# A change to a kernel

A Trainium2 kernel in raw Bass. Each change is traced through the code before it is run; then its result is given, and at the end why.

## The inputs

From the reference program:

~~~python
D_MODEL = 1024
BATCH = 1
SEQ = 512
DEPTH = 1
DEC_BATCH = 1
DEC_SEQ = 64
PAST_LEN = 512
CHUNK = 64
N_META = 16
RET_HEADS = 4
RET_DK = 64
RET_DV = 128
SWA_HEADS = 8
SWA_KV_HEADS = 2
SWA_HD = 64
WINDOW = 128
ROPE_THETA = 10000.0
N_GROUPS = 4
EXPERTS_PER_GROUP = 8
N_EXPERTS = N_GROUPS * EXPERTS_PER_GROUP
TOP_K_IN_GROUP = 2
EXPERT_FF = 256
EPS = 1e-6
NEG_INF = -1e30
RET_Q = RET_HEADS * RET_DK
RET_V = RET_HEADS * RET_DV
SWA_Q = SWA_HEADS * SWA_HD
SWA_KV = SWA_KV_HEADS * SWA_HD
MIX_WIDTH = RET_V + SWA_Q
IN_WIDTH = 2 * RET_Q + 2 * RET_V + SWA_Q + 2 * SWA_KV
SPLIT_POINTS = (RET_Q, 2 * RET_Q, 2 * RET_Q + RET_V, 2 * RET_Q + 2 * RET_V,
                2 * RET_Q + 2 * RET_V + SWA_Q, 2 * RET_Q + 2 * RET_V + SWA_Q + SWA_KV)
kernel_name = "hymba_retention_swa_hmoe_stream_step"
_drawn_inputs = setup_inputs
def setup_inputs(seed: int = 0) -> dict:
    key = jax.random.key(seed)
    ks = jax.random.split(key, 20)
    def nrm(k, shape, scale):
        return jax.random.normal(k, shape, jnp.float32) * scale
    return {
        "x_prompt": nrm(ks[0], (BATCH, SEQ, D_MODEL), 1.0),
        "x_sample": nrm(ks[1], (DEC_BATCH, DEC_SEQ, D_MODEL), 1.0),
        "cache_ret_state": nrm(ks[2], (DEPTH, DEC_BATCH, RET_HEADS, RET_DK, RET_DV), 0.1),
        "cache_swa_k": nrm(ks[3], (DEPTH, DEC_BATCH, WINDOW, SWA_KV_HEADS, SWA_HD), 1.0),
        "cache_swa_v": nrm(ks[4], (DEPTH, DEC_BATCH, WINDOW, SWA_KV_HEADS, SWA_HD), 1.0),
        "meta_tokens": nrm(ks[5], (N_META, D_MODEL), 1.0),
        "norm1_g": 1.0 + nrm(ks[6], (DEPTH, D_MODEL), 0.01),
        "w_in": nrm(ks[7], (DEPTH, D_MODEL, IN_WIDTH), D_MODEL ** -0.5),
        "q_norm_g": 1.0 + nrm(ks[8], (DEPTH, SWA_HD), 0.01),
        "k_norm_g": 1.0 + nrm(ks[9], (DEPTH, SWA_HD), 0.01),
        "ret_norm_g": 1.0 + nrm(ks[10], (DEPTH, RET_V), 0.01),
        "attn_sinks": nrm(ks[11], (DEPTH, SWA_HEADS), 0.5),
        "w_out": nrm(ks[12], (DEPTH, MIX_WIDTH, D_MODEL), MIX_WIDTH ** -0.5),
        "norm2_g": 1.0 + nrm(ks[13], (DEPTH, D_MODEL), 0.01),
        "w_group": nrm(ks[14], (DEPTH, D_MODEL, N_GROUPS), D_MODEL ** -0.5),
        "w_expert": nrm(ks[15], (DEPTH, D_MODEL, N_EXPERTS), D_MODEL ** -0.5),
        "w_gate": nrm(ks[16], (DEPTH, N_EXPERTS, D_MODEL, EXPERT_FF), D_MODEL ** -0.5),
        "w_up": nrm(ks[17], (DEPTH, N_EXPERTS, D_MODEL, EXPERT_FF), D_MODEL ** -0.5),
        "w_down": nrm(ks[18], (DEPTH, N_EXPERTS, EXPERT_FF, D_MODEL), EXPERT_FF ** -0.5),
    }
def setup_inputs(seed=0):
    import zlib
    import numpy as np
    out = dict(_drawn_inputs(seed))
    spreads = {}
    factors = {'norm1_g': 3.028,
     'q_norm_g': 8.0,
     'k_norm_g': 5.223,
     'ret_norm_g': 2.754,
     'attn_sinks': 8.0,
     'norm2_g': 3.124}
    for name, (base, spread) in spreads.items():
        noise = np.random.default_rng([zlib.crc32(name.encode()), seed]).standard_normal(out[name].shape)
        drawn = base * np.exp(spread * noise) if base else spread * noise
        out[name] = __import__('jax').numpy.asarray(drawn.astype(out[name].dtype))
    for name, factor in factors.items():
        out[name] = (out[name] * factor).astype(out[name].dtype)
    return out
~~~

## The kernel

This version passes the check below. Parts that the changes do not touch are left out, as marked.

~~~python
from contextlib import ExitStack
import numpy as np
import concourse.bass as bass
from concourse import mybir
ALU = mybir.AluOpType
ACT = mybir.ActivationFunctionType
F32 = mybir.dt.float32
F32R = mybir.dt.float32r
I32 = mybir.dt.int32
AX_X = mybir.AxisListType.X
P = 128
D = 1024
KD = D // P
SEQ, DEC, NMETA = 512, 64, 16
T_TOK = SEQ + DEC
T_ALL = T_TOK + NMETA
NT = 5
TAIL = 4
CH = 64
PAST = 512
RH, RDK, RDV = 4, 64, 128
QH, HD = 8, 64
WINDOW = 128
BAND = WINDOW + CH
KEYS = BAND + NMETA
CACHE0 = T_ALL
NG, EPG = 4, 8
NE = NG * EPG
NPAIR = NE // 2
# ... lines 30 to 36 stand in the diff
CAP = 64
LEVELS = T_TOK // CAP
PER_LEVEL = 7
EPS = 1e-6
NEG = -1e30
OFF = 65.0
FAR = 2047.0
C_RQK, C_RV, C_RG, C_SQ, C_SKV = 0, 512, 1024, 1536, 2048
CHUNKS = [(C_SKV, 256), (C_SQ, 512), (C_RQK, 512), (C_RV, 512), (C_RG, 512)]
SKV, SQ, RQK, RV, RG = range(5)
RING = 12
OUT_K = [4, 5, 6, 7, 0, 1, 2, 3]
ORDER = [TAIL, 0, 1, 2, 3]
UNITS = [(t, g, hh) for t in ORDER for g in range(2) for hh in range(2)]
RUNITS = [(t, par) for t in ORDER for par in range(2)]
OUT0 = len(CHUNKS)
OUT1 = OUT0 + 1
NJ = NT * (OUT0 + 2)
SIDES = 6
DEEP = 3
ENTRIES = [(SKV, q) for q in range(4)] + [(c, k) for c in range(1, OUT0 + 2) for k in range(KD)]
ENTRY = {e: i for i, e in enumerate(ENTRIES)}
def job_of(c, t):
    return NT * c + ORDER.index(t)
# ... lines 61 to 69 left out
def plan():
    lots = halves()
    at = {x: n for n, x in enumerate(lots)}
    before = [[] for _ in range(len(lots) + 8)]
    after = [[] for _ in range(len(lots) + 8)]
    behind = [[] for _ in range(len(lots) + 8)]
    def done(c, t):
# ... lines 77 to 88 left out
    for c in range(OUT0 + 2):
        for t in ORDER if c > SKV else ORDER[2:]:
            after[done(c, t)].append(("evict", c, t))
    for c in range(2, OUT0 + 2):
        first = at[c - 1, ORDER[0], 0]
        for k in range(KD):
            s = first + (k + 1 if k < 4 else 8 + (k - 4) // 2)
            after[s] += weights(ENTRY[c, k])
    for i, t in enumerate(ORDER):
        after[done(SKV, ORDER[max(i, 2)])].append(("sums", SKV, t))
    s = done(SKV, ORDER[-1])
# ... lines 100 to 104 left out
    for t in ORDER:
        s = done(SQ, t)
# ... lines 107 to 109 left out
        behind[done(RQK, t)].append(("post", RQK, t))
    u0 = done(SQ, ORDER[0]) + 3
# ... lines 112 to 122 left out
    for i, t in enumerate(ORDER):
        after[r0 - 2 + i if i < 2 else r0 - 1 + 2 * i].append(("rT", t))
        after[done(RG, t)].append(("gate", t))
# ... lines 126 to 133 left out
    for n in range(2):
        for i, t in enumerate(ORDER):
            s = done(OUT0 + n, t)
# ... lines 137 to 187 left out
    step = np.stack([p, np.where(p < DEC, p, p - DEC)], 0)[..., None] + 1.0
# ... lines 189 to 199 left out
def root_steps(eng, step, x, tmp, out=None):
# ... lines 201 to 213 left out
def stream_step(nc, consts, x_prompt, x_sample, cache_ret_state, cache_swa_k, cache_swa_v,
# ... lines 215 to 227 left out
    with ExitStack() as ctx:
        def sb(name, shape, dt=F32):
            return ctx.enter_context(nc.sbuf_tensor(name, shape, dt))
        def sem(name):
            return ctx.enter_context(nc.semaphore(name))
# ... lines 233 to 240 left out
        with nc.sbuf_tensor("x_sb", [P, NT, D], F32) as x_sb:
# ... lines 242 to 247 left out
        g1T = sb("g1T", [P, KD])
        g2_both = sb("g2_both", [P, 2, KD])
# ... lines 250 to 253 left out
        w_router = sb("w_router", [P, KD, NG + NE])
        small = sb("small", [P, 160])
# ... lines 256 to 273 left out
        def sba(name, shape, dt=F32):
            return attn.enter_context(nc.sbuf_tensor(name, shape, dt))
# ... lines 276 to 294 left out
        ret_aT = sba("ret_aT", [P, DEEP, 2, P])
        o_rows = sba("o_rows", [P, DEEP, 2, P])
        part_r = sba("part_r", [P, DEEP, 2, P])
        part = rv[:, 0:2, :].rearrange("p a (j n) -> p a j n", j=4)
        xT_hi_b = sba("xT_hi_b", [P, 4, T_ALL], F32R)
        xT_lo_b = sba("xT_lo_b", [P, 4, T_ALL], F32R)
        xT_hi_a = sba("xT_hi_a", [P, 4, T_ALL], F32R)
        xT_lo_a = sba("xT_lo_a", [P, 4, T_ALL], F32R)
        xT_hi, xT_lo = (xT_hi_a, xT_hi_b), (xT_lo_a, xT_lo_b)
        mix_hi = sba("mix_hi", [P, 4, T_TOK], F32R)
        mix_lo = sba("mix_lo", [P, 4, T_TOK], F32R)
        w_hi = sba("w_hi", [P, RING, 512], F32R)
        with nc.sbuf_tensor("w_raw", [P, RING, 512], F32) as w_raw:
            pass
        w_lo = sba("w_lo", [P, RING, 512], F32R)
        attn.close()
        xgT = sb("xgT", [P, 2, KD, P])
        xg_flat = xgT[:, :, :, :].rearrange("p u k n -> p (u k n)")
        hnT = xg_flat[:, 0:12 * P].rearrange("p (b j n) -> p b j n", b=DEEP, j=4)
        xsq = xg_flat[:, 12 * P:16 * P]
        logits = sb("logits", [P, NT, NG + NE])
        r4 = sb("r4", [P, NT, NG])
        r4b = sb("r4b", [P, NT, NG])
# ... lines 318 to 328 stand in the diff
        with nc.sbuf_tensor("row_oh", [P, 2 * NT, P], F32R) as row_oh:
            pass
        y_sb = sb("y_sb", [P, 2, D])
        actv = sb("actv", [P, FF])
        actT = sb("actT", [P, 2, P])
        def gu_unit(p, e):
            return (0 if p == 0 else 6 * p - 2 if p < LAST else 6 * p) + 2 * e
        def gu_at(p, e, m):
            return 2 * m + e if p == 0 else gu_unit(p, e) + m
        def dn_unit(p, e):
            return (6 * p + 8 if p < LAST - 1 else 6 * p + 4) + e
        def units(i, n):
            i %= NUNIT
            return w_moe_a[:, i:i + n, :] if i < UNITS_A else w_moe_b[:, i - UNITS_A:i - UNITS_A + n, :]
        tmp_k = glu_flat[:, 0:2 * NT * NE].rearrange("p (k t e) -> p k t e", k=2, t=NT)
        r32 = glu_flat[:, 2 * NT * NE:3 * NT * NE].rearrange("p (t g e) -> p t g e", t=NT, g=NG)
        rank1 = actv[:, 0:NT * NE].rearrange("p (t e) -> p t e", t=NT)
        oh_e = actT[:, :, :].rearrange("p a n -> p (a n)")[:, 0:2 * NT * EPG].rearrange(
            "p (k t e) -> p k t e", k=2, t=NT)
        chosen = sb("chosen", [P, NT + 1, NE], F32R)
        el = sb("el", [P, NT, EPG])
        el2 = sb("el2", [P, NT, EPG])
        cand = sb("cand", [P, NT, EPG])
        oh = sb("oh", [P, 2, NT, NE])
        pair_wr = oh[:, :, :, :].rearrange("p k t e -> p (k t) e")
        rank_k, row_k, row_l = small[:, 60:70], small[:, 70:80], small[:, 80:90]
        lvl_a, lvl_b, level0 = small[:, 130:140], small[:, 140:150], small[:, 150:151]
        pair_dst = sb("pair_dst", [P, 2 * NT, 2 * NPAIR], F32R)
        wr_k = sb("wr_k", [P, 2, NT, 2])
        idx = sb("idx", [P, 2 * NPAIR], I32)
        idx_now = sb("idx_now", [P, 2, 1], I32)
        wr = sb("wr", [P, 2, NPAIR])
        wr_now = sb("wr_now", [P, 2, 1])
# ... lines 362 to 364 left out
        def y_tok(t, k):
            n = 2 * t + k
            return units(YTOK_UNIT + n // 2, 1)[:, 0, n % 2 * D:n % 2 * D + D]
        banks = ctx.enter_context(nc.psum_tensor("banks", [P, 8, 512], F32))
        acc2, sideA = banks[:, 0:2, :], banks[:, 2:8, :]
        acc, side = banks[:, 0:NT, :], banks[:, NT:8, :]
        side3 = side[:, 2, :]
        found = acc[:, NT - 1, :]
# ... lines 373 to 460 left out
        e_exp = sem("e_exp")
        e_act = sem("e_act")
        aT_ps = sem("aT_ps")
        aT_ev = sem("aT_ev")
        y_ps = sem("y_ps")
        y_ev = sem("y_ev")
        y_out = [sem(f"y_out{u}") for u in range(2)]
        L_idx = sem("L_idx")
        L_col = sem("L_col")
        L_w = sem("L_w")
        L_xg = sem("L_xg")
        L_xt = sem("L_xt")
        L_xe = sem("L_xe")
        L_gu = sem("L_gu")
        L_ex = sem("L_ex")
        L_act = sem("L_act")
        L_at = sem("L_at")
        L_ae = sem("L_ae")
        L_y = sem("L_y")
        L_ye = sem("L_ye")
        L_out = sem("L_out")
        L_step = sem("L_step")
        glu_step = sem("glu_step")
        L_oh = sem("L_oh")
# ... lines 485 to 490 stand in the diff
        yl_hi = sem("yl_hi")
        yl_lo = sem("yl_lo")
        oh_fin = sem("oh_fin")
        fin_ps = sem("fin_ps")
        fin_out = sem("fin_out")
        st_out = sem("st_out")
        kv_out = sem("kv_out")
        STEPS = plan()
        def evicted(j):
            c, i = divmod(j, NT)
            if c < RG:
                return acc_free, j + 1
            return (gate_ev, i + 1) if c == RG else (x2_add, j - NT * OUT0 + 1)
        nth = {}
        for kind in {x[0] for x in STEPS}:
            for i, x in enumerate(y for y in STEPS if y[0] == kind):
                nth[x[:-1]] = i + 1
        st_nth = {}
        for x in STEPS:
            if x[0] in ("meta_state", "ro"):
                st_nth[x[:-1]] = len(st_nth) + 1
        block = ctx.enter_context(nc.Block())
        @block.sync
        def _(sp):
# ... lines 515 to 539 left out
            def load_gu_of(p, e):
                for m, v in enumerate((gate_v, up_v)):
                    sp.dma_start(units(gu_at(p, e, m), 1)[:, 0, :], v[2 * p + e]).then_inc(gu_in[p % 4], 16)
# ... lines 543 to 545 left out
            def load_dn(p):
                for e in range(2):
                    sp.dma_start(units(dn_unit(p, e), 1)[:, 0, :], down_v[2 * p + e]).then_inc(dn_in[p % 4], 16)
# ... lines 549 to 552 left out
            sp.dma_start(g1T[:, :], norm1_g.rearrange("o (p k) -> p (o k)", k=KD)).then_inc(id_in, 16)
# ... lines 554 to 561 left out
            for k in range(KD):
                load_weights(SQ, k)
            for c in (RQK, RV, RG):
                for k in range(KD):
# ... lines 566 to 575 left out
            for k in range(4, KD):
# ... lines 577 to 584 left out
            for k in range(4, KD):
                load_weights(OUT1, k)
            load_gu(1)
            load_dn(0)
            sp.wait_ge(acc_done, NJ)
            load_gu(2)
            load_dn(1)
            for p in range(3, LAST):
                for e in range(2):
                    if p > 3:
                        sp.wait_ge(gu_ps, p - 2)
                    elif e:
                        sp.wait_ge(gate_ps, 1)
                    load_gu_of(p, e)
                if p > 3:
                    sp.wait_ge(y_ps, p - 3)
                else:
                    sp.wait_ge(gu_ps, 1)
                load_dn(p - 1)
            sp.wait_ge(gu_ps, LAST - 2)
            load_dn(LAST - 1)
            load_gu_of(LAST, 0)
            sp.wait_ge(y_ps, LAST - 3)
            load_gu_of(LAST, 1)
            sp.wait_ge(gu_ps, LAST - 1)
            load_dn(LAST)
# ... lines 611 to 624 stand in the diff
            for u in range(2):
                sp.wait_ge(y_out[u], YOUT[u])
            for t in range(NT):
                n = out_rows(t)
                for k in range(2):
                    row0 = k * T_TOK + P * t
                    sp.dma_start(y_tok(t, k)[0:n, :], y_d[row0:row0 + n, :]).then_inc(yg_in[t], 16)
            yp = y_prompt.rearrange("o (t p) d -> p (o t) d", p=P)
            ys = y_sample.rearrange("o s d -> (o s) d")
            for t in range(NT):
                sp.wait_ge(y_fin, t + 1)
                if t < TAIL:
                    sp.dma_start(yp[:, t, :], x_sb[:, t, :]).then_inc(fin_out, 16)
                else:
                    sp.dma_start(ys, x_sb[0:DEC, t, :]).then_inc(fin_out, 16)
            sp.wait_ge(fin_out, 16 * NT)
        @block.gpsimd
        def _(pool):
            rt = w_router[:, :, :]
            def alone():
                pool.sem_inc(pool_pass, 1)
            pool.dma_start(g2_both[:, :, :], norm2_g).then_inc(g_in, 16)
            pool.dma_start(retgT[:, :], ret_norm_g).then_inc(g_in, 16)
# ... lines 648 to 652 left out
            def step(ins):
                ins.then_inc(root_step, 1)
                steps[0] += 1
                pool.wait_ge(root_step, steps[0])
            def low(e, b):
                s = e % RING
                pool.wait_ge(hi_done, nth["hi", e])
                nc.gpsimd.tensor_tensor(w_lo[:, s, :], w_raw[:, s, :], w_hi[:, s, :].bitcast(F32), ALU.subtract
# ... lines 661 to 692 left out
            def scatter(p):
                u = p % 2
                pool.wait_ge(y_ev, p + 1)
                pool.indirect_dma_start(out=y_d, out_offset=bass.IndirectOffsetOnAxis(
                                            ap=idx[:, NPAIR + p:NPAIR + p + 1], axis=0),
# ... lines 698 to 705 left out
            for p in range(LAST):
                if p + 4 < NPAIR:
# ... lines 708 to 711 left out
            with pool.If(n_most > CAP):
                pool.wait_ge(xg_ps, NPAIR)
                with pool.Fori(1, LEVELS) as lv:
                    pool.wait_ge(L_idx, lv)
                    alone()
                    with pool.Fori(0, NPAIR) as p:
                        it = (lv - 1) * NPAIR + p
                        pool.wait_ge(L_xt, it + 1)
                        alone()
                        nc.gpsimd.tensor_copy(idx_now[:, 0, :], idx[:, bass.ds(p, 1)]).then_inc(L_col, 1)
                        nc.gpsimd.tensor_copy(idx_now[:, 1, :], idx[:, bass.ds(p + NPAIR, 1)]).then_inc(L_col, 1)
                        pool.wait_ge(L_col, it * 2 + 2)
# ... lines 724 to 727 left out
                        pool.wait_ge(L_ye, it + 2)
# ... lines 729 to 733 left out
                        pool.wait_ge(L_out, it * 16 + 16)
                        pool.sem_inc(L_done, 1)
        @block.tensor
        def _(pe):
# ... lines 738 to 742 left out
            def xT(t, half, b):
# ... lines 744 to 749 left out
                xv = x_sb[0:R, t, :].rearrange("p (q k) -> p k q", k=KD)
# ... lines 751 to 755 left out
            def job(c, t, half, b):
# ... lines 757 to 773 left out
                for kk in range(4 * half, 4 * half + 4):
# ... lines 775 to 785 left out
                    for q, (a, w) in enumerate(((a_hi, wh), (a_hi, wl), (a_lo, wh))):
                        l = mm(acc2[0:R, j % 2, 0:width], a[:, P * t:P * t + R], w, start=(kk == 0 and q == 0),
                               stop=(kk == KD - 1 and q == 2))
# ... lines 789 to 963 left out
            def find_rows(c, table, oh_rows, half=None):
                for j in range(2 * NT):
                    if half is not None and j % NT == 0:
                        pe.wait_ge(half, j // NT + 1)
                    l = mm(found[:, c:c + 2 * NPAIR], oh_rows[:, j, :], table[:, j, :], start=(j == 0),
# ... lines 969 to 972 left out
            def rows_T(u, into=side):
                gv = xg[:, u, :].rearrange("p (q k) -> p k q", k=KD)
                for k in range(KD):
                    l = nc.tensor.transpose(into[:, k // 4, (k % 4) * P:(k % 4) * P + P], gv[:, k, :], ident)
                return l
            def gate_up(u, at_e, xu):
                for k in range(KD):
                    for e in range(2):
                        l = mm(acc[64 * e:64 * e + 64, u, :].rearrange("p (m f) -> p m f", m=2),
                               xgT[:, xu, k, 64 * e:64 * e + 64], units(at_e[e], 2)[:, :, k * FF:k * FF + FF],
                               start=(k == 0), stop=(k == KD - 1))
                return l
# ... lines 985 to 989 left out
            def down(at_e):
                for n in range(2):
                    for j in range(2):
                        for e in range(2):
                            l = mm(acc[64 * e:64 * e + 64, 2 + n, :], actT[:, j, 64 * e:64 * e + 64],
                                   units(at_e[e], 1)[:, 0, j * D + n * 512:j * D + n * 512 + 512],
                                   start=(j == 0), stop=(j == 1))
                return l
# ... lines 998 to 1003 left out
            def gate_up_of(p):
                pe.wait_ge(xg_ev, p + 1)
                pe.wait_ge(gu_in[p % 4], p // 4 * 64 + 64)
                gate_up(p % 2, [gu_unit(p, e) for e in range(2)], p % 2).then_inc(gu_ps, 1)
            def act_T_of(p):
                pe.wait_ge(e_act, p + 1)
                act_T().then_inc(aT_ps, 1)
            def down_last():
                pe.wait_ge(aT_ev, LAST + 1)
                pe.wait_ge(y_ev, LAST)
                pe.wait_ge(dn_in[LAST % 4], LAST // 4 * 32 + 32)
                for n in range(2):
                    for j in range(2):
                        for e in range(2):
                            l = mm(acc[64 * e:64 * e + 64, 2 + n, :], actT[:, j, 64 * e:64 * e + 64],
                                   units(dn_unit(LAST, e), 1)[:, 0, j * D + n * 512:j * D + n * 512 + 512],
                                   start=(j == 0), stop=(j == 1))
                    l.then_inc(y_ps, 1)
            def last_rows(i, t, n):
                R, b = out_rows(t), FIN_BANKS[i] + n
                pe.wait_ge(yl_hi, n + 1)
                pe.wait_ge(yl_lo, n + 1)
                cols = slice(n * 512, n * 512 + 512)
                mm(banks[0:R, b, :], oh_last[:, t, 0:R], y_last[:, 0, cols], start=(i >= PE_ROWS), stop=False)
                return mm(banks[0:R, b, :], oh_last[:, t, 0:R], y_last[:, 1, cols], start=False, stop=True)
            def down_of(p):
                pe.wait_ge(aT_ev, p + 1)
                pe.wait_ge(dn_in[p % 4], p // 4 * 32 + 32)
                if p:
                    pe.wait_ge(y_ev, p)
                down([dn_unit(p, e) for e in range(2)]).then_inc(y_ps, 1)
            pe.wait_ge(idx_ready, 1)
            rows_of_pair(0)
            pe.wait_ge(xg_in[1], 16)
            rows_T(1, acc[:, 2:4, :]).then_inc(xg_ps, 1)
            pe.wait_ge(xg_ev, 1)
            pe.wait_ge(gu_in[0], 64)
            for m in range(2):
                for k in range(KD):
                    for e in range(2):
                        l = mm(acc[64 * e:64 * e + 64, 0, m * FF:m * FF + FF], xgT[:, 0, k, 64 * e:64 * e + 64],
                               units(gu_at(0, e, m), 1)[:, 0, k * FF:k * FF + FF], start=(k == 0), stop=(k == KD - 1))
                l.then_inc(gu_ps if m else gate_ps, 1)
            gate_up_of(1)
            pe.wait_ge(wr_ready, 1)
            find_rows(32, pair_wr, row_oh.bitcast(F32)).then_inc(wr_ps, 1)
            rows_of_pair(2)
            act_T_of(0)
            down_of(0)
            for p in range(2, LAST):
                rows_of_pair(p + 1)
                act_T_of(p - 1)
                gate_up_of(p)
# ... lines 1057 to 1071 stand in the diff
                    pe.wait_ge(L_oh, lv)
                    find_rows(0, pair_dst, row_oh)
                    find_rows(32, pair_wr, row_oh.bitcast(F32)).then_inc(L_ips, 1)
                    with pe.Fori(0, NPAIR) as p:
                        it = (lv - 1) * NPAIR + p
                        pe.wait_ge(L_xg, it * 16 + 16)
# ... lines 1078 to 1096 stand in the diff
                    if n:
                        l.then_inc(fin_ps, 1)
            for i in (3, 4):
                if i == 4:
                    pe.wait_ge(y_fin, 1)
                for n in range(2):
                    l = last_rows(i, i, n)
                l.then_inc(fin_ps, 1)
        @block.scalar
        def _(act):
            af = nc.scalar.activation
            steps = [0]
            def step(ins):
                ins.then_inc(act_step, 1)
                steps[0] += 1
                act.wait_ge(act_step, steps[0])
            squared = [0]
            ck = cache_swa_k.rearrange("o b w g d -> (o b w) (g d)")
            cv = cache_swa_v.rearrange("o b w g d -> (o b w) (g d)")
            act.dma_start(cache_k[:, :], ck).then_inc(kv_in, 16)
            act.dma_start(cache_v[:, :], cv).then_inc(kv_in, 16)
            cs = cache_ret_state.rearrange("o b (i h) k v -> (h k) (o b i) v", h=2)
            for i in range(2):
                act.dma_start(state_s[:, i, :], cs[:, i, :]).then_inc(kv_in, 16)
            def xT(t, half, b):
                R = rows_of(t)
                n = nth["xT", t, half]
                if half == 0:
# ... lines 1125 to 1129 left out
                    af(rqk[0:R, 0:2, :].rearrange("p a n -> p (a n)"), x_sb[0:R, t, :], ACT.Square,
                       accum_out=ssq[0:R, t:t + 1]).then_inc(sq_done, 1)
                act.wait_ge(xt_part, n)
                nc.scalar.copy(xT_hi[half][:, :, P * t:P * t + R], part[:, half, :, 0:R]).then_inc(xt_hi, 1)
            def evict(c, t, b):
# ... lines 1135 to 1142 left out
                if c == SKV:
                    act.wait_ge(rstd_ready, 1)
                    af(sk[0:R, t, :], a[:, 0:P], ACT.Copy, scale=r1)
                    af(sv[0:R, t, :], a[:, P:2 * P], ACT.Copy, scale=r1).then_inc(acc_free, 1)
# ... lines 1147 to 1151 left out
                af(dst, a, ACT.Copy, scale=r1).then_inc(acc_free, 1)
            def squares_of(c, t, b):
# ... lines 1154 to 1158 left out
                if c == SKV:
                    af(h_sq[0:R, 0:P], sk[0:R, t, :], ACT.Square).then_inc(raw_sq, 1)
                else:
                    af(h_sq[0:R, :], sq[0:R, ORDER.index(t) % 2].rearrange("p h g d -> p (h g d)"), ACT.Square
                       ).then_inc(raw_sq, 1)
            def gate_of(t, b):
# ... lines 1165 to 1167 left out
                af(gate[0:R, t, :], acc2[0:R, j % 2, :], ACT.Sigmoid, scale=rstd1[0:R, t:t + 1]).then_inc(gate_z, 1)
            def high(e, b):
                s = e % RING
                act.wait_ge(raw_in[s], 16 * (e // RING + 1))
                nc.scalar.copy(w_hi[:, s, :], w_raw[:, s, :]).then_inc(hi_done, 1)
# ... lines 1173 to 1187 left out
            def kT(t, b):
                R = rows_of(t)
                act.wait_ge(k_ps, nth["kT", t])
                if t == TAIL:
                    nc.scalar.copy(skT[:, CACHE0:CACHE0 + P], sideA[:, b, P:2 * P])
                nc.scalar.copy(skT[:, P * t:P * t + R], sideA[:, b, 0:R]).then_inc(kT_ev, 1)
            def rT_(t, b):
# ... lines 1195 to 1199 left out
                nc.scalar.copy(rT[:, i % 2, :, 0:R],
                               sideA[:, b, :].rearrange("p (j n) -> p j n", j=4)[:, :, 0:R]).then_inc(rT_ev, 1)
            def score(i, b):
# ... lines 1203 to 1208 left out
                for hl in range(2):
                    af(probs[0:R, q, hl, :], sideA[0:R, b, 256 * hl:256 * hl + KEYS], ACT.Exp,
                       scale=rstd_qk[0:R, h + hl:h + hl + 1], bias=soft[0:R, q, 2 + hl:3 + hl],
                       accum_out=soft[0:R, q, 4 + hl:5 + hl])
                af(soft[0:R, q, 8:10], soft[0:R, q, 6:8], ACT.Exp).then_inc(s_exp, 1)
            def probs_T(i, b):
# ... lines 1215 to 1219 left out
                nc.scalar.copy(probsT[:, q, 0, :, 0:R],
                               sideA[:, b, 0:2 * P].rearrange("p (j n) -> p j n", j=2)[:, :, 0:R])
                nc.scalar.copy(probsT[0:CH + NMETA, q, 1, :, 0:R],
                               sideA[0:CH + NMETA, b, 2 * P:].rearrange("p (j n) -> p j n", j=2)[:, :, 0:R]
                               ).then_inc(pT_ev, 1)
            def value(i, b):
# ... lines 1226 to 1228 left out
                nc.scalar.copy(mix_hi[:, 2 * g + hh, P * t:P * t + R], sideA[:, b, 0:R]).then_inc(o_hi, 1)
            def ret_out(m, b):
# ... lines 1231 to 1234 left out
                af(squares[0:R, m % DEEP, :], sideA[0:R, b, 2 * P:], ACT.Square).then_inc(ro_sq, 1)
            def ret_T(m, b):
# ... lines 1237 to 1239 left out
                nc.scalar.copy(xT_hi_a[:, par:4:2, P * t:P * t + R], part_r[:, m % DEEP, :, 0:R]).then_inc(rm_hi, 1)
# ... lines 1241 to 1246 left out
            def square(n, t, b):
                R = out_rows(t)
                act.wait_ge(*evicted(job_of(OUT0 + n, t)))
                act.wait_ge(ssq_clear, 2)
                if nth["square", n, t] > 1:
                    act.wait_ge(sq2, nth["square", n, t] - 1)
                if n:
                    act.dma_start(hn_d[P * t:P * t + R, :], x_sb[0:R, t, :]).then_inc(hn_out, 16)
                af(xsq[0:R, :], x_sb[0:R, t, 512 * n:512 * n + 512], ACT.Square,
                   accum_out=ssq2[0:R, n, t:t + 1]).then_inc(sq2, 1)
            does = {"hi": high, "xT": xT, "evict": evict, "sums": squares_of, "gate": gate_of, "meta_v": meta_v,
                    "kv_out": keys_out, "kT": kT, "rT": rT_,
                    "score": score, "pT": probs_T, "value": value, "ro": ret_out, "rm": ret_T,
                    "states_out": states_out, "square": square}
            for kind, *args in STEPS:
                if kind in does:
                    does[kind](*args)
            act.wait_ge(r_exp, 1)
            step(af(r4b[:, :, :], r4[:, :, :], ACT.Exp))
            af(small[:, 20:25], small[:, 25:30], ACT.Exp).then_inc(r_expd, 1)
            af(small[:, 155:156], ident[:, 0:1], ACT.Sigmoid)
            def pair_out(p):
                u = p % 2
                act.wait_ge(y_ps, p + 1)
                if p >= 2:
# ... lines 1272 to 1291 stand in the diff
                act.wait_ge(y_out[0], YOUT[0])
                act.wait_ge(y_out[1], YOUT[1])
                act.sem_inc(L_ye, 1)
                act.sem_inc(L_done, 1)
                with act.Fori(1, LEVELS) as lv:
                    with act.Fori(0, NPAIR) as p:
                        it = (lv - 1) * NPAIR + p
                        act.wait_ge(L_gu, it + 1)
                        act.wait_ge(L_wrn, it + 1)
                        af(glu[:, 0, :], acc[:, 0, 0:FF], ACT.Sigmoid, scale=wr_now[:, 0, :]).then_inc(L_ex, 1)
# ... lines 1302 to 1307 stand in the diff
            ts = nc.vector.tensor_scalar
            stt = nc.vector.scalar_tensor_tensor
            red = nc.vector.tensor_reduce
            steps = [0]
            def step(ins):
                ins.then_inc(dve_step, 1)
                steps[0] += 1
                dve.wait_ge(dve_step, steps[0])
            step(nc.vector.memset(ssq[:, :], 1.0))
            dve.sem_inc(ssq_clear, 1)
            step(nc.vector.memset(ssq_qk[:, :], 1.0))
            step(nc.vector.memset(ssq2[:, :, :], 1.0))
            dve.sem_inc(ssq_clear, 1)
            def xT_low(n):
                t, half = ORDER[(n - 1) // 2], (n - 1) % 2
                R = rows_of(t)
                dve.wait_ge(xt_hi, n)
                dst = (slice(None), slice(None), slice(P * t, P * t + R))
                tt(xT_lo[half][dst], part[:, half, :, 0:R], xT_hi[half][dst].bitcast(F32), ALU.subtract
                   ).then_inc(xt_lo, 1)
            def xT(t, half, b):
                R = rows_of(t)
                n = nth["xT", t, half]
# ... lines 1331 to 1341 left out
            def rows_factor(b):
# ... lines 1343 to 1349 left out
                step(ts(small[:, 100:108], iota[:, 0:8], -OFF, None, ALU.add))
# ... lines 1351 to 1443 left out
            def value(i, b):
# ... lines 1445 to 1448 left out
                tt(mix_lo[:, 2 * g + hh, tok], sideA[:, b, 0:R], mix_hi[:, 2 * g + hh, tok].bitcast(F32),
                   ALU.subtract).then_inc(o_lo, 1)
# ... lines 1451 to 1502 left out
            def ret_T(m, b):
# ... lines 1504 to 1513 left out
                tt(xT_lo_a[dst], part_r[:, q, :, 0:R], xT_hi_a[dst].bitcast(F32), ALU.subtract).then_inc(rm_lo, 1)
# ... lines 1515 to 1555 left out
            col = lambda lo: small[:, lo:lo + NT]
            def wide(ap, n):
                return ap.unsqueeze(2).to_broadcast([P, NT, n])
            def iota_n(n):
                return small[:, 100:100 + n].unsqueeze(1).to_broadcast([P, NT, n])
# ... lines 1561 to 1565 left out
            step(tt(r4[:, :, :], gl, wide(col(30), NG), ALU.subtract))
# ... lines 1567 to 1572 left out
            step(tt(el[:, :, :], el[:, :, :], wide(col(35), EPG), ALU.subtract))
# ... lines 1574 to 1589 left out
            o2_sum = tmp_k[:, 0].rearrange("p t e -> p (t e)").rearrange("p (j a) -> p j a", a=NPAIR)
            by_kind = [P, 2 * NT, 2, NPAIR]
# ... lines 1592 to 1612 left out
            def rows_to_idx():
                return ts(idx[:, :], found[:, 0:2 * NPAIR], FAR, None, ALU.add)
            def to_wr():
                return nc.vector.tensor_copy(wr[:, :, :].rearrange("p c a -> p (c a)"), found[:, 32:32 + 2 * NPAIR])
# ... lines 1617 to 1619 left out
            def rows_in(p, at=side):
# ... lines 1621 to 1624 left out
                tt(xgT[:, u], at[:, 0:2, :].rearrange("p b (j n) -> p (b j) n", j=4),
                   g2T.unsqueeze(2).to_broadcast([P, KD, P]), ALU.mult).then_inc(xg_ev, 1)
# ... lines 1627 to 1629 left out
            dve.sem_inc(r_exp, 1)
            step(nc.vector.tensor_copy(wr_k[:, :, :, 0], rstd2[:, :].unsqueeze(1).to_broadcast([P, 2, NT])))
            pick(rank_k[:, :], ps_rank, pick_tmp)
            pick(row_k[:, :], row1, pick_tmp)
            step(nc.vector.memset(level0[:, :], 0.0))
            rows_in(0)
            dve.wait_ge(r_expd, 1)
            step(red(col(50), r4b[:, :, :], AX_X, ALU.add))
            step(ts(col(55), col(20), 1.0, None, ALU.add))
            step(tt(col(50), col(50), col(55), ALU.mult))
            step(nc.vector.reciprocal(w_k[:, 0, :], col(50)))
            step(tt(w_k[:, 1, :], w_k[:, 0, :], col(20), ALU.mult))
            step(tt(wr_k[:, :, :, 1], w_k[:, :, :], rstd2[:, :].unsqueeze(1).to_broadcast([P, 2, NT]), ALU.mult))
            step(tt(pair_wr[:, :, :].rearrange("p j (c a) -> p j c a", c=2),
                    o2_sum.unsqueeze(2).to_broadcast(by_kind),
                    wr_k[:, :, :, :].rearrange("p k t c -> p (k t) c").unsqueeze(3).to_broadcast(by_kind), ALU.mult))
            dve.sem_inc(wr_ready, 1)
            dve.sem_inc(slots_ready, 1)
            def rows_of_level(one):
                one(ts(lvl_a[:, :], rank_k[:, :], level0[:, 0:1], None, ALU.subtract))
                one(ts(lvl_b[:, :], lvl_a[:, :], 0.0, None, ALU.is_ge))
                one(stt(out=lvl_b[:, :], in0=lvl_a[:, :], scalar=float(CAP), in1=lvl_b[:, :], op0=ALU.is_lt, op1=ALU.mult))
                one(tt(lvl_a[:, :], lvl_a[:, :], row_k[:, :], ALU.add))
# ... lines 1653 to 1669 stand in the diff
                    dve.wait_ge(y_ps, p)
                nc.vector.tensor_copy(actT[:, :, :], side3[:, 0:2 * P].rearrange("p (j n) -> p j n", j=2)
                                      ).then_inc(aT_ev, 1)
            rows_in(1, acc[:, 2:4, :])
# ... lines 1674 to 1685 stand in the diff
                                in1=small[:, 156:157].to_broadcast([P, P]), op0=ALU.add, op1=ALU.is_equal)
                    l.then_inc(oh_fin, 1)
            def row_in(t, k):
# ... lines 1689 to 1698 stand in the diff
                    dve.wait_ge(y_out[u], YOUT[u])
                with dve.Fori(1, LEVELS) as lv:
                    dve.wait_ge(L_done, (lv - 1) * NPAIR + 1)
                    seen = [0]
                    def one(ins):
                        ins.then_inc(L_step, 1)
                        seen[0] += 1
                        dve.wait_ge(L_step, (lv - 1) * PER_LEVEL + seen[0])
                    one(ts(level0[:, :], level0[:, :], float(CAP), None, ALU.add))
                    rows_of_level(one)
                    assert seen[0] == PER_LEVEL
                    dve.sem_inc(L_oh, 1)
                    dve.wait_ge(L_ips, lv)
                    dve.wait_ge(L_xt, (lv - 1) * NPAIR + 1)
                    to_wr()
                    rows_to_idx().then_inc(L_idx, 1)
                    with dve.Fori(0, NPAIR) as p:
                        it = (lv - 1) * NPAIR + p
                        dve.wait_ge(L_xt, it + 2)
                        tt(xgT[:, 0], side[:, 0:2, :].rearrange("p b (j n) -> p (b j) n", j=4),
                           g2T.unsqueeze(2).to_broadcast([P, KD, P]), ALU.mult).then_inc(L_xe, 1)
# ... lines 1720 to 1729 stand in the diff
                tt(x_sb[0:R, i, :], x_sb[0:R, i, :], banks[0:R, b:b + 2, :].rearrange("p b n -> p (b n)"), ALU.add
# ... lines 1731 to 1736 stand in the diff
            row_in(3, 0)
            row_in(3, 1)
            sums_in(2)
            row_in(4, 0)
            row_in(4, 1)
            sums_in(3)
            sums_in(4)
_INS = ["x_prompt", "x_sample", "cache_ret_state", "cache_swa_k", "cache_swa_v", "meta_tokens", "norm1_g",
        "w_in", "q_norm_g", "k_norm_g", "ret_norm_g", "attn_sinks", "w_out", "norm2_g", "w_group",
        "w_gate", "w_up", "w_down"]
_OUTS = [(1, SEQ, D), (1, DEC, D), (1, 1, RH, RDK, RDV), (1, 1, WINDOW, 2, HD), (1, 1, WINDOW, 2, HD),
         (1, 1, RH, RDK, RDV), (1, 1, WINDOW, 2, HD), (1, 1, WINDOW, 2, HD)]
def kernel(**inputs):
    import numpy as _np
    import concourse.bacc as _bacc
    from concourse import mybir as _mybir
    from concourse.bass_utils import run_bass_kernel_spmd as _run
    nc = _bacc.Bacc("TRN2", target_bir_lowering=False, num_devices=1)
    table, _ = constants()
    arrays, args = {"in_consts_dram": table}, []
    args.append(nc.dram_tensor("in_consts_dram", table.shape, _mybir.dt.float32, kind="ExternalInput").ap())
    for name in _INS:
        a = _np.ascontiguousarray(inputs[name])
        if name == "norm2_g":
            a = _np.stack([a.reshape(P, KD), a.reshape(KD, P).T], 1)
        if name == "w_group":
            a = _np.concatenate([a[0], _np.asarray(inputs["w_expert"])[0]], 1).reshape(KD, P, NG + NE)
# ... lines 1764 to 1773 left out
~~~

## The check

Each version is built for the chip and then run in the instruction-level simulator with its race detector on. The run must end, and the outputs must be finite and agree with the reference within bounds. A version can fail by a data race, a semaphore race, a deadlock, NaN or inf, wrong values, a read of memory that it has not written, or a refusal by the build. The simulator fills memory that was never written with NaN and refuses most reads of bytes that still belong to an earlier tile.

## Change 1, to the kernel above

~~~diff
--- before.py
+++ after.py
@@ -30,7 +30,7 @@
 FF = 256
 UNITS_A, UNITS_B = 10, 8
 NUNIT = UNITS_A + UNITS_B
-FIN_UNIT, YTOK_UNIT = 6, 10
+FIN_UNIT, OVER_UNIT, YTOK_UNIT = 14, 6, 6
 LAST = NPAIR - 1
 YOUT = [16 * (NPAIR // 2), 16 * (NPAIR // 2 - 1)]
 FIN_BANKS, PE_ROWS = [4, 0, 6, 2, 4], 3
@@ -318,11 +318,11 @@
         oh_g = sb("oh_g", [P, NT, NG])
         glu = sb("glu", [P, 2, FF])
         glu_flat = glu[:, :, :].rearrange("p a n -> p (a n)")
-        with nc.sbuf_tensor("units_ahead", [P, FIN_UNIT, KD * FF], F32):
+        w_moe_a = sb("w_moe_a", [P, UNITS_A, KD * FF])
+        with nc.sbuf_tensor("units_ahead", [P, FIN_UNIT - UNITS_A, KD * FF], F32):
             with nc.sbuf_tensor("y_last", [P, 2, D], F32R) as y_last:
                 with nc.sbuf_tensor("oh_last", [P, NT, P], F32R) as oh_last:
                     pass
-        w_moe_a = sb("w_moe_a", [P, UNITS_A, KD * FF])
         w_moe_b = sb("w_moe_b", [P, UNITS_B, KD * FF])
         rows = sb("rows", [P, 2, D])
         xg = rows
@@ -485,6 +485,7 @@
         L_ips = sem("L_ips")
         L_wrn = sem("L_wrn")
         L_done = sem("L_done")
+        L_glu = sem("L_glu")
         yg_in = [sem(f"yg_in{t}") for t in range(NT)]
         y_fin = sem("y_fin")
         y_zero = sem("y_zero")
@@ -611,14 +612,14 @@
             sp.wait_ge(slots_ready, 1)
             n_most = sp.value_load(most_i[0:1, 0:1], min_val=0, max_val=T_TOK)
             with sp.If(n_most > CAP):
-                sp.wait_ge(y_ps, NPAIR + 1)
+                sp.wait_ge(y_ps, LAST)
                 with sp.Fori(1, LEVELS) as lv:
                     with sp.Fori(0, NPAIR) as p:
                         it = (lv - 1) * NPAIR + p
                         sp.wait_ge(L_y, it + 1)
                         for e in range(2):
                             for m, v in enumerate((gate_v, up_v, down_v)):
-                                sp.dma_start(units(2 * e + m if m < 2 else 4 + e, 1)[:, 0, :],
+                                sp.dma_start(units(OVER_UNIT + (2 * e + m if m < 2 else 4 + e), 1)[:, 0, :],
                                              v[bass.ds(p * 2 + e, 1)].rearrange("o p n -> p (o n)")
                                              ).then_inc(L_w, 16)
                 sp.wait_ge(L_done, NPAIR * (LEVELS - 1) + 1)
@@ -1057,15 +1058,10 @@
                 down_of(p - 1)
             act_T_of(LAST - 1)
             down_of(LAST - 1)
-            gate_up_of(LAST)
-            act_T_of(LAST)
-            down_last()
             pe.wait_ge(slots_ready, 1)
             n_most = pe.value_load(most_i[0:1, 0:1], min_val=0, max_val=T_TOK)
             with pe.If(n_most > CAP):
                 pe.wait_ge(y_ev, LAST)
-                pe.wait_ge(yl_hi, 2)
-                pe.wait_ge(yl_lo, 2)
                 pe.sem_inc(L_xt, 1)
                 pe.sem_inc(L_y, 1)
                 with pe.Fori(1, LEVELS) as lv:
@@ -1078,19 +1074,24 @@
                         rows_T(0).then_inc(L_xt, 1)
                         pe.wait_ge(L_xe, it + 1)
                         pe.wait_ge(L_w, it * 96 + 96)
-                        gate_up(0, (0, 2), 0).then_inc(L_gu, 1)
+                        gate_up(0, (OVER_UNIT, OVER_UNIT + 2), 0).then_inc(L_gu, 1)
                         pe.wait_ge(L_act, it + 1)
                         act_T().then_inc(L_at, 1)
                         pe.wait_ge(L_ae, it + 1)
                         pe.wait_ge(L_ye, it + 1)
-                        down((4, 5)).then_inc(L_y, 1)
+                        down((OVER_UNIT + 4, OVER_UNIT + 5)).then_inc(L_y, 1)
                 pe.wait_ge(L_ye, NPAIR * (LEVELS - 1) + 1)
-            pe.wait_ge(oh_fin, 1)
-            pe.wait_ge(aT_ev, NPAIR)
-            for i in range(PE_ROWS):
+            def second_row(i):
                 pe.wait_ge(yg_in[i], 32)
                 for n in range(2):
                     mm(banks[:, FIN_BANKS[i] + n, :], ident, y_tok(i, 1)[:, n * 512:n * 512 + 512], start=True, stop=False)
+            gate_up_of(LAST)
+            second_row(0)
+            act_T_of(LAST)
+            down_last()
+            for i in range(1, PE_ROWS):
+                second_row(i)
+            pe.wait_ge(oh_fin, 1)
             for n in range(2):
                 for i in range(3):
                     l = last_rows(i, i, n)
@@ -1272,20 +1273,17 @@
                     act.wait_ge(y_out[u], p // 2 * 16)
                 nc.scalar.copy(y_sb[:, u, :], acc[:, 2:4, :].rearrange("p b n -> p (b n)")).then_inc(y_ev, 1)
             def pair_exp(p):
+                of = wr[:, 0, p:p + 1] if p < LAST else small[:, 157:158]
                 act.wait_ge(gu_ps, p + 1)
                 if p:
                     act.wait_ge(e_act, p)
-                af(glu[:, 0, :], acc[:, p % 2, 0:FF], ACT.Sigmoid, scale=wr[:, 0, p:p + 1]).then_inc(e_exp, 1)
+                af(glu[:, 0, :], acc[:, p % 2, 0:FF], ACT.Sigmoid, scale=of).then_inc(e_exp, 1)
             act.wait_ge(wr_ev, 1)
             pair_exp(0)
             for p in range(1, LAST):
                 pair_exp(p)
                 pair_out(p - 1)
             pair_out(LAST - 1)
-            pair_exp(LAST)
-            for n in range(2):
-                act.wait_ge(y_ps, NPAIR + n)
-                nc.scalar.copy(y_last[:, 0, n * 512:n * 512 + 512], acc[:, 2 + n, :]).then_inc(yl_hi, 1)
             act.wait_ge(slots_ready, 1)
             n_most = act.value_load(most_i[0:1, 0:1], min_val=0, max_val=T_TOK)
             with act.If(n_most > CAP):
@@ -1302,6 +1300,11 @@
                         act.wait_ge(L_y, it + 2)
                         act.wait_ge(L_done, it + 1)
                         nc.scalar.copy(y_sb[:, 0, :], acc[:, 2:4, :].rearrange("p b n -> p (b n)")).then_inc(L_ye, 1)
+                act.wait_ge(L_act, NPAIR * (LEVELS - 1))
+            pair_exp(LAST)
+            for n in range(2):
+                act.wait_ge(y_ps, NPAIR + n)
+                nc.scalar.copy(y_last[:, 0, n * 512:n * 512 + 512], acc[:, 2 + n, :]).then_inc(yl_hi, 1)
         @block.vector
         def _(dve):
             tt = nc.vector.tensor_tensor
@@ -1653,17 +1656,18 @@
                 one(tt(row_l[:, :], lvl_a[:, :], lvl_b[:, :], ALU.mult))
                 one(tt(row_oh[:, :, :], iota.unsqueeze(1).to_broadcast([P, 2 * NT, P]),
                        row_l[:, :].unsqueeze(2).to_broadcast([P, 2 * NT, P]), ALU.is_equal))
-            def glu_steps(u, wait, scales):
+            def glu_steps(u, wait, scales, done=glu_step):
                 stt(out=glu[:, 1, :], in0=acc[:, u, 0:FF], scalar=scales[0], in1=glu[:, 0, :],
-                    op0=ALU.mult, op1=ALU.mult).then_inc(glu_step, 1)
-                dve.wait_ge(glu_step, wait + 1)
+                    op0=ALU.mult, op1=ALU.mult).then_inc(done, 1)
+                dve.wait_ge(done, wait + 1)
                 return stt(out=actv[:, :], in0=acc[:, u, FF:2 * FF], scalar=scales[1], in1=glu[:, 1, :],
                            op0=ALU.mult, op1=ALU.mult)
             def act_in(p):
                 dve.wait_ge(e_exp, p + 1)
                 if p:
                     dve.wait_ge(aT_ps, p)
-                glu_steps(p % 2, p, [wr[:, c, p:p + 1] for c in range(2)]).then_inc(e_act, 1)
+                of = wr[:, :, p] if p < LAST else small[:, 157:159]
+                glu_steps(p % 2, p, [of[:, c:c + 1] for c in range(2)]).then_inc(e_act, 1)
             def actT_in(p):
                 dve.wait_ge(aT_ps, p + 1)
                 if p:
@@ -1674,12 +1678,13 @@
             dve.wait_ge(wr_ps, 1)
             step(to_wr())
             dve.sem_inc(wr_ev, 1)
-            for p in range(NPAIR):
+            for p in range(LAST):
                 act_in(p)
                 if p + 2 < NPAIR:
                     rows_in(p + 2)
                 actT_in(p)
                 if p == LAST - 1:
+                    nc.vector.tensor_copy(small[:, 157:159], wr[:, :, LAST:NPAIR].rearrange("p c o -> p (c o)"))
                     step(nc.vector.tensor_copy(small[:, 156:157], idx[:, LAST:NPAIR]))
                     for t in range(NT):
                         l = stt(out=oh_last[:, t, :], in0=iota, scalar=float(P * t - 1),
@@ -1689,10 +1694,6 @@
                 R = out_rows(t)
                 dve.wait_ge(yg_in[t], 32)
                 step(tt(x_sb[0:R, t, :], x_sb[0:R, t, :], y_tok(t, k)[0:R, :], ALU.add))
-            for n in range(2):
-                dve.wait_ge(yl_hi, n + 1)
-                tt(y_last[:, 1, n * 512:n * 512 + 512], acc[:, 2 + n, :],
-                   y_last[:, 0, n * 512:n * 512 + 512].bitcast(F32), ALU.subtract).then_inc(yl_lo, 1)
             n_most = dve.value_load(most_i[0:1, 0:1], min_val=0, max_val=T_TOK)
             with dve.If(n_most > CAP):
                 for u in range(2):
@@ -1720,10 +1721,13 @@
                         nc.vector.tensor_copy(wr_now[:, :, :], wr[:, :, bass.ds(p, 1)]).then_inc(L_wrn, 1)
                         dve.wait_ge(L_wrn, it + 1)
                         dve.wait_ge(L_ex, it + 1)
-                        glu_steps(0, NPAIR + it, [wr_now[:, c, :] for c in range(2)]).then_inc(L_act, 1)
+                        glu_steps(0, it, [wr_now[:, c, :] for c in range(2)], L_glu).then_inc(L_act, 1)
                         dve.wait_ge(L_at, it + 1)
                         nc.vector.tensor_copy(actT[:, :, :], side3[:, 0:2 * P].rearrange("p (j n) -> p j n", j=2)
                                               ).then_inc(L_ae, 1)
+                dve.wait_ge(L_y, NPAIR * (LEVELS - 1) + 1)
+            act_in(LAST)
+            actT_in(LAST)
             def sums_in(i):
                 R, b = out_rows(i), FIN_BANKS[i]
                 dve.wait_ge(fin_ps, i + 1)
@@ -1731,6 +1735,10 @@
                    ).then_inc(y_fin, 1)
             for t in range(2):
                 row_in(t, 0)
+            for n in range(2):
+                dve.wait_ge(yl_hi, n + 1)
+                tt(y_last[:, 1, n * 512:n * 512 + 512], acc[:, 2 + n, :],
+                   y_last[:, 0, n * 512:n * 512 + 512].bitcast(F32), ALU.subtract).then_inc(yl_lo, 1)
             sums_in(0)
             row_in(2, 0)
             sums_in(1)
~~~

### Trace

1. The diff, hunk by hunk.
 - Constants: `FIN_UNIT` 6→14, new `OVER_UNIT` 6, `YTOK_UNIT` 10→6.
 - Allocation: `w_moe_a` is allocated first, then the placeholder of `FIN_UNIT - UNITS_A` = 4 units, `y_last` and `oh_last`, which alias `w_moe_b`.
 - New semaphore `L_glu`.
 - SP overflow: waits `y_ps >= LAST` and loads units 6..11.
 - PE: pair 15 moves behind the overflow `If`; the `yl_hi`/`yl_lo` waits there go; `second_row(0)` sits inside pair 15; the `aT_ev` wait goes and `oh_fin` moves.
 - ACT: pair 15 moves behind the `If`; its scale comes from `small[:, 157:158]`; new wait on `L_act`.
 - DVE: `glu_steps` takes a semaphore; the pair loop stops at 14; `wr` of pair 15 is saved to `small[:, 157:159]`; pair 15 follows the `If`; the `yl_lo` work follows two `row_in` calls.

2. Units, with NPAIR = 16, LAST = 15, NUNIT = 18.
 - Gate/up of pair 13: 76, 78 → units 4..7. Of pair 14: 82, 84 → 10..13. Of pair 15: 90, 92 → 0..3.
 - Down of pair 12: 80, 81 → 8, 9. Of pair 13: 86, 87 → 14, 15. Of pair 14: 88, 89 → 16, 17. Of pair 15: 94, 95 → 4, 5.
 - Pair 15 therefore holds 0..5. Overflow takes 6..9 for gate/up and 10, 11 for down; `units(6, 2)` and `units(8, 2)` stay inside `w_moe_a`. The last readers of 6..11 are pairs 12, 13 and 14, all done at `y_ps` = 15. No overlap with pair 15.

3. Where do `y_last` and `oh_last` land? A unit is 2048 × 4 = 8192 bytes. `y_last` is 2 × 1024 × 4 = 8192 bytes, unit 14; `oh_last` is 5 × 128 × 4 = 2560 bytes, inside unit 15. Both were the down weights of pair 13. `oh_last` is written after `actT_in(14)`, which has `dve.wait_ge(y_ps, p)` with p = 14, so `down_of(13)` is finished. `y_last` is written still later. Closed, and the space total does not grow.

4. `y_tok(t, k)` uses units 6..10. The loads wait for `y_out[0]` = 128 and `y_out[1]` = 112, that is, pairs 0..14 scattered. Those scatters follow `y_ev` 15 and so `y_ps` 15; units 6..10 are free. On overflow SP also waits `L_done` 129, which follows the last `L_out`. Closed.

5. PSUM. `gate_up_of(15)` writes bank 1, last read in `act_in(13)`. `second_row(0)` writes banks 4, 5: bank 4 was read by `to_wr`, bank 5 by `rows_in(15)`, and `xg_ev` 16 has been waited for. `act_T_of(15)` writes bank 7. `down_last` waits `aT_ev` 16 and `y_ev` 15, then writes banks 2, 3. `second_row(1)` writes banks 0, 1: bank 1's reader is `act_in(15)`, whose `e_act` 16 precedes `act_T_of(15)`. `second_row(2)` writes 6, 7: the bank 7 reader is `actT_in(15)`, covered by `aT_ev` 16 in `down_last`. So the removed `aT_ev` wait has a substitute.

6. Deadlock without overflow? SP loads `y_tok` after pairs 0..14 only, so `second_row(0)` gets `yg_in[0]` = 32. DVE runs `act_in(15)`, then `actT_in(15)` waits `aT_ps` 16, which PE reaches after `second_row(0)`. Then `row_in(0, 0)` and `row_in(1, 0)` need only those loads. `yl_hi` comes from ACT after `y_ps` 16 and 17; `last_rows` waits `yl_lo`. No cycle.

7. Overflow counts: LEVELS = 9, so 8 × 16 = 128 trips. `L_act` reaches 128 and `L_y` reaches 129, matching the new waits. `glu_step` ends at 16; `L_glu` starts at wait value 1 for it = 0 and ends at 128. Pair 15's `xgT` slot is 1 while the overflow uses slot 0. Closed.

8. The new name: `small[:, 157:159]`. The visible columns end at 155 (the `Sigmoid` warm-up) and 156, and `small` has 160, so the slice is in bounds. The view `wr[:, :, LAST:NPAIR]` is [128, 2, 1], and folding a size-1 dimension leaves two elements at step 16, which is a legal pattern.

9. Who orders its first read on ACT? The write is on DVE: `nc.vector.tensor_copy(small[:, 157:159], ...)`, with no increment, after `actT_in(14)`. The next line is `step(...)`, which increments `dve_step`, and DVE alone waits on that in the printed lines. The first later increment meant for another engine is `l.then_inc(oh_fin, 1)`.
 The read is in `pair_exp(15)` on ACT: `scale=of`, `of = small[:, 157:158]`. Does any wait before it rest on an increment issued after the copy?

10. ACT's waits on the path without overflow:
 - `act.wait_ge(e_act, p)` with p = 15: met by `act_in(14)`, before the copy in DVE's program.
 - `act.wait_ge(gu_ps, p + 1)` = 16: from `gate_up_of(15)`. Its waits are `xg_ev` 16, given by `rows_in(15)` at DVE's p = 13, earlier still, and `gu_in[3]` 256, a weight load that rests on `gu_ps` and on `y_ps` 12.
 - `pair_out(14)`: `y_ps` 15, from `down_of(14)`, which waits `aT_ev` 15, incremented by `actT_in(14)`, the instruction just in front of the copy.
 - `slots_ready`: incremented before the pair loop.
 None passes through the copy.

11. Could `oh_fin` reach ACT another way? PE's `pe.wait_ge(oh_fin, 1)` now stands after `down_last()` and the remaining `second_row` calls, so it is behind `gu_ps` 16. `second_row(0)` is also behind it. The `y_out` waits in `pair_out` concern scatters of earlier pairs. No edge is found. The Trainium skill's overview page says the engines run in parallel and synchronize only through semaphores, so an increment made just before the copy does not cover it.

12. Does overflow supply the edge? There ACT waits `L_wrn`, which DVE increments after the copy and the `step` behind it, so that path is ordered. The mean load is 576 × 2 / 32 = 36 slots per expert against CAP = 64, so the plain path is the likely one, though the routing cannot be computed here.

13. DVE's own read in `act_in(15)` comes after the `step` wait on a later instruction of a queue the Trainium skill's PSUM page calls strict FIFO, then five `stt` instructions and the wait on `e_exp` 16. This neighbour gives no separate finding.

14. Weighing. Units, banks, counts and the order of the moved pair close. The old scale `wr[:, 0, p:p + 1]` was covered by `wr_ev`; the new copy in `small` carries no signal to ACT. In time the short copy probably finishes before `down_of(14)` and `gate_up_of(15)`, so values would likely be right, but nothing orders the DVE write of `small[:, 157:158]` with the ACT read whenever overflow is not taken. The forecast is a data race reported there; the remaining doubt is whether the run takes the overflow path.

Verdict before the run: it fails with a data race (chance of passing: 17 in 100).

### Result

The version failed with a data race.

~~~text
RaceCondition: Single-core race (core 0)
READ(small) without proper synchronization with prior op WRITE(small) which is DVE instruction #546, but this READ is only synchronized with DVE instructions through #545.
Prior Instruction I-5892 : DVE TensorCopy out=[dt.float32@small_set+157:[[160, 128], [1, 2]]] in=[dt.float32@wr_set+15:[[32, 128], [16, 2]]] 
Current Instruction I-4622 : ACT Activation wait:S[e_act]>=15 out=[dt.float32@glu_set:[[512, 128], [1, 256]]] in=[dt.float32@banks_set+512:[[4096, 128], [1, 256]], 0, dt.float32@small_set+157:[[160, 128], [1, 1]], 0] func=ActivationFunctionType.Sigmoid  update:S[e_exp]++1
~~~

## Trying a fix

Steps 9 and 10 found it: DVE #546 writes `small` 157:159 behind #545, the last increment that the ACT Sigmoid's waits cover; its wait `e_act` >= 15 is earlier still. Copying before `dve.sem_inc(wr_ev, 1)`, which ACT already awaits, supplies the edge without a new semaphore.

~~~diff
--- before.py
+++ after.py
@@ -1678,4 +1678,5 @@
             dve.wait_ge(wr_ps, 1)
             step(to_wr())
+            step(nc.vector.tensor_copy(small[:, 157:159], wr[:, :, LAST:NPAIR].rearrange("p c o -> p (c o)")))
             dve.sem_inc(wr_ev, 1)
             for p in range(LAST):
@@ -1685,5 +1686,4 @@
                 actT_in(p)
                 if p == LAST - 1:
-                    nc.vector.tensor_copy(small[:, 157:159], wr[:, :, LAST:NPAIR].rearrange("p c o -> p (c o)"))
                     step(nc.vector.tensor_copy(small[:, 156:157], idx[:, LAST:NPAIR]))
                     for t in range(NT):
~~~

The copy now completes under its own `step` wait before `wr_ev` rises, and ACT waits for `wr_ev` before every `pair_exp`. `wr` already holds pair 15 then, and overflow rewrites `wr` only later. No space is added, and `step` counts its own extra increment. The remaining risks are a left-out user of columns 157 and 158 and a second fault in the moved pair that the first one hid; banks and units appear closed. Chance of passing: 85 in 100.

The patched version passed the check.

The run confirms that the reported race is gone and the outputs agree with the reference; it was not run on a chip. The patch cures the fault and leaves the rest of the change in place. It gives up the late copy: `pair_exp(0)` now also waits for a value that only pair 15 uses. An `act.wait_ge(oh_fin, 1)` before `pair_exp(LAST)` would be another place to mend (not run). The overflow path was likely not taken.

## Why change 1 failed

The deciding rule is the one the Trainium skill's overview page states: engines run in parallel and synchronize only through semaphores, so an increment covers only what is complete before it. Before the change, `wr_ev` followed `step(to_wr())` and so covered the scale read from `wr`.

A chip has the same missing order. The copy moves two elements per partition, and `down_of(14)` and `gate_up_of(15)` stand between `actT_in(14)` and the read, so a wrong scale is possible but unlikely (not run).

The trace in hindsight. The forecast was right. Steps 9 to 11 decided it, and they hold: they looked for an increment issued after the copy and found none before ACT's read.

Step 12 left open which path runs; with overflow, `L_wrn` would have ordered the read, so overflow was likely not taken. The claims of steps 2 to 7 fit the patched version, which leaves those lines alone and passes; its overflow path is likely untested. Step 6 ruled out a cycle from the printed lines only, and step 12 did not compute the routing.

To carry over. When a change moves an operand another engine reads into a new buffer, find an increment, carried by the write or ordered after its completion, that the reader waits on, directly or through a chain. One issued by the instruction just before the write does not cover it.
